# A change to a kernel

A Trainium2 kernel in Tile. Each change is traced through the code before it is run; then its result is given, and at the end why.

## The inputs

From the reference program:

~~~python
D_MODEL = 1024
BATCH = 1
SEQ = 128
DEPTH = 2
DEC_BATCH = 1
DEC_SEQ = 256
PAST_LEN = 128
GRID_W = 64
D_MIX = 1024
DIFF_HEADS = 4
DIFF_HD = 32
DIFF_VD = 64
LRU_W = 512
LRU_BLOCKS = 8
LRU_BW = 64
CONV_W = 4
CONV_LEFT = 2
LRU_C = 8.0
MLA_HEADS = 4
Q_RANK = 192
KV_RANK = 128
NOPE_DIM = 64
ROPE_DIM = 32
MLA_VD = 64
QK_DIM = 96
D_FF = 2816
N_MOD = 9
ROPE_BASE = 10000.0
Q_BLOCK = 128
EPS = 1e-6
SPLITS = [256, 256, 256, 512, 512, 192, 128, 32]
D_IN = 2144
kernel_name = "hybrid_diff_lru_mla_prefix_dit_step"
~~~

The reference program's inputs, by name, type and shape:

~~~text
x_prompt: float32 [1, 128, 1024]
x_sample: float32 [1, 256, 1024]
cache_diff_k: float32 [1, 2, 128, 4, 2, 32]
cache_diff_v: float32 [1, 2, 128, 4, 64]
cache_mla_ckv: float32 [1, 2, 128, 128]
cache_mla_krope: float32 [1, 2, 128, 32]
state_lru: float32 [1, 2, 2, 512]
c: float32 [1, 1024]
c_ctx: float32 [1024]
norm_g: float32 [2, 3, 1024]
w_ada: float32 [2, 1024, 9216]
b_ada: float32 [2, 9216]
w_ffn_in: float32 [2, 2, 1024, 5632]
w_ffn_out: float32 [2, 2, 2816, 1024]
w_in: float32 [2, 1024, 2144]
w_out: float32 [2, 1024, 1024]
diff_qk_norm: float32 [2, 2, 32]
diff_lambda: float32 [2, 4, 32]
diff_subln: float32 [2, 64]
lru_conv_w: float32 [2, 4, 512]
lru_conv_b: float32 [2, 512]
lru_w_gate: float32 [2, 2, 2, 8, 64, 64]
lru_b_gate: float32 [2, 2, 2, 512]
lru_lambda: float32 [2, 2, 512]
mla_cq_norm: float32 [2, 192]
mla_ckv_norm: float32 [2, 128]
mla_w_uq: float32 [2, 192, 384]
mla_w_ukv: float32 [2, 128, 512]
mla_qk_norm: float32 [2, 2, 96]
~~~

## The kernel

This version passes the check below. Parts that the changes do not touch are left out, as marked.

~~~python
import math
from contextlib import ExitStack
import numpy as np
import concourse.bass as bass
import concourse.tile as tile
from concourse import mybir
from concourse._compat import with_exitstack
F32 = mybir.dt.float32
F32R = mybir.dt.float32r
AF = mybir.ActivationFunctionType
ALU = mybir.AluOpType
AX = mybir.AxisListType
PSUM = bass.MemoryType.PSUM
P = 128
D = 1024
KD = 8
DFF = 2816
KF = 22
TC = 128
TL = 256
T = TC + TL
GAP = 3
TG = T + GAP
L0 = TC + GAP
# ... lines 25 to 30 stand in the diff
    AF.Silu: "silu",
    AF.Exp: "exp",
    AF.Sigmoid: "sigmoid",
    AF.Tanh: "sigmoid",
    AF.Sqrt: "sqrt",
    AF.Gelu_apprx_tanh: "gelu",
    AF.Abs_reciprocal_sqrt: "ars",
# ... lines 38 to 67 left out
def hybrid_step_kernel(
# ... lines 69 to 104 left out
    new_mla_ckv,
    new_mla_krope,
    new_state_lru,
):
    nc = tc.nc
    ctx.enter_context(nc.allow_non_contiguous_dma(reason="small strided parameter loads"))
    const = ctx.enter_context(tc.tile_pool(name="const", bufs=1))
# ... lines 112 to 118 stand in the diff
    phase = {"set": None, "cur": [], "prev": []}
    def act(out, in_, func, **kw):
        ins = nc.scalar.activation(out, in_, func, **kw)
        s = ACT_SET.get(func)
        if s is not None:
            if s != phase["set"]:
                phase["prev"] = phase["cur"]
                phase["cur"] = []
                phase["set"] = s
            for p in phase["prev"]:
                tc.add_manual_dep(ins.ins, p, no_sync, reason="activation table order")
            phase["cur"].append(ins.ins.name)
        return ins
    def S(name, shape=(P, T), dtype=F32):
        return sp.tile(list(shape), dtype, name=name, tag="S", padded_shape=None)
    def LT(name, shape=(P, T), dtype=F32):
        return sp.tile(list(shape), dtype, name=name, tag="L", bufs=20)
    TBUFS = {"ht": 3, "sq": 3, "y": 2, "v": 2, "rt": 1, "acc": 1}
# ... lines 137 to 143 stand in the diff
    def small(name, shape):
        return const.tile(list(shape), F32, name=name)
    mm = nc.tensor.matmul
    V = nc.vector
    kc0 = small("kc0", (P, 2 * P))
# ... lines 149 to 151 left out
    def cm(i, p0=0, p1=P, n0=0, n1=P):
        t, i = (kc0, i) if i < 2 else (kc1, i - 2)
        return t[p0:p1, i * P + n0 : i * P + n1]
    ident = cm(C_ID)
# ... lines 156 to 167 left out
    NG = 10
    G_DQ, G_DK, G_SUB, G_CQA, G_CQB, G_CKV, G_QN, G_QR, G_KN, G_KR = range(NG)
# ... lines 170 to 200 left out
        ps = PS("psv", "p1")
# ... lines 202 to 206 left out
    sc = small("sc", (P, KD, 32))
# ... lines 208 to 210 left out
    vC = [rows_to_cols(rowsC[0], 72, "vC0"), None]
    def g_norm(l, s):
        return vB[:, (l * 3 + s) * KD : (l * 3 + s) * KD + KD]
    mods = {}
    def new_mods(s):
        if s not in mods:
            md = mp.tile([P, 24, 2], F32, name="md", tag="md", bufs=6)
            am = mp.tile([P, KD, 2], F32, name="am", tag="am", bufs=6)
            mods[s] = (md, am)
        return mods[s]
    def ada_first(i):
        md, am = new_mods(0)
        bank = PS("ada0", "p1")
# ... lines 224 to 226 left out
                x = wp.tile([P, HALF_K, 256], F32, name="adax", tag="X")
# ... lines 228 to 242 left out
        sb = mp.tile([P, 512], F32, name="adasb", tag="adasb", bufs=1)
        nc.scalar.copy(sb[:, 0:P], bank[:, 0:P])
        ps = PS("psada", "p2")
        nc.tensor.transpose(ps[:, 0:P], sb[:, 0:P], ident)
        m = slice(2 * i, 2 * i + 2)
        V.tensor_tensor(
# ... lines 249 to 251 left out
            ALU.add,
        )
        V.scalar_tensor_tensor(
            am[:, m, :],
            md[:, KD + 2 * i : KD + 2 * i + 2, :],
            1.0,
            g_norm(0, 0)[:, m].unsqueeze(2).to_broadcast([P, 2, 2]),
# ... lines 259 to 334 stand in the diff
            nc.tensor.transpose(ps[:, t * P : (t + 1) * P], xtok[t][:, k * P : (k + 1) * P], ident)
        nc.scalar.copy(xT[:, k, :], ps[:, 0:T])
        square_acc(k)
    def split(src, name, shape=(P, T), pool=S, h_on_act=True):
        h = pool(name + "H", shape, F32R)
        lo = pool(name + "L", shape, F32R)
# ... lines 341 to 346 stand in the diff
            n = src.shape[1]
# ... lines 348 to 355 stand in the diff
        mm(out, wh, xl, start=False, stop=False)
        mm(out, wl, xh, start=False, stop=last)
    def rsqrt_newton(v_ps, n, scale, eps, z):
        if eps is not None:
            v = TT("v", "v")[:, 0:n]
            V.tensor_scalar(v, v_ps, scale, eps, op0=ALU.mult, op1=ALU.add)
            scale = 1.0
        else:
            v = v_ps
        y = TT("y", "y")[:, 0:n]
        act(y, v, AF.Abs_reciprocal_sqrt, scale=scale)
        act(z, y, AF.Square)
# ... lines 368 to 390 stand in the diff
        if not last:
            square_acc(k)
    def ffn_slab(s, f, q):
        win = w_ffn_in[s // 3, (s % 3) // 2]
        rows = slice(q * HALF_K * P, (q + 1) * HALF_K * P)
        return wslab(
            [(win[rows, f * P : (f + 1) * P], 0), (win[rows, DFF + f * P : DFF + (f + 1) * P], P)], HALF_K, 256
        )
    def ffn(s, hs, last, ready=None):
        l, i = divmod(s, 3)
        wout = w_ffn_out[l, i // 2]
        acts = []
        ready = ready or {}
        for f in range(KF):
            slabs = ready.get(f) or [ffn_slab(s, f, q) for q in range(2)]
            pg, pu = PS("pg", "pw"), PS("pu", "pw")
            for o, ps in ((0, pg), (P, pu)):
                for k in range(KD):
                    h, lo = slabs[k // HALF_K]
                    kk = k % HALF_K
                    mm3(ps[:, 0:T], h[:, kk, o : o + P], lo[:, kk, o : o + P], *hs[k], k == 0, k == KD - 1)
            sg = TT("sg", "ht")
# ... lines 413 to 435 stand in the diff
                    store_y(m + j)
    ytok = [None] * 3
    def store_y(k):
        ps = PS("psy", "p1")
        for t in range(3):
            nc.tensor.transpose(ps[:, t * P : (t + 1) * P], xT[:, k, t * P : (t + 1) * P], ident)
# ... lines 442 to 450 left out
    def rope_tail(dst, src):
        ps = PS("psr", "p2")
        mm(ps[:, 0:TL], cm(C_SW), src, start=True, stop=True)
        t = TT("rt", "rt", (P, TL))
        V.tensor_tensor(t, ps[:, 0:TL], sin_t, ALU.mult)
        V.tensor_tensor(dst, src, cos_t, ALU.mult)
        V.tensor_tensor(dst, dst, t, ALU.add)
    def head_norm(parts, n, g_n, g_r, outs):
        ps = PS("pss", "p1")
        order = (0, 1, 2)
        for i_, j in enumerate(order):
            t = TT("hsq", "sq")[:, 0:n]
            act(t, parts[j], AF.Square)
            mm(ps[:, 0:n], cm((C_N0, C_N1, C_B32)[j]), t, start=(i_ == 0), stop=(i_ == 2))
        r = rsqrt_newton(ps[:, 0:n], n, 1.0 / 96, EPS, t)
        V.scalar_tensor_tensor(outs[2], parts[2], g_r, r, ALU.mult, ALU.mult)
        for j in range(2):
            ps = PS("psb", "p1")
            mm(ps[:, 0:n], cm(C_R0 + j), r, start=True, stop=True)
            V.scalar_tensor_tensor(outs[j], parts[j], g_n, ps[:, 0:n], ALU.mult, ALU.mult)
    caches, ukvs = {}, {}
    def cache_prep(l):
        ukv = mp.tile([P, 512], F32, name="ukv", tag="ukv", bufs=1)
        wukv = mla_w_ukv[l].rearrange("r (h d) -> r h d", d=P)
        for a in range(2):
            nc.gpsimd.dma_start(
                ukv[:, a * 256 : (a + 1) * 256].rearrange("p (h d) -> p h d", h=4), wukv[:, :, a * 64 : (a + 1) * 64]
            )
        ukvs[l] = ukv
        cdk = mp.tile([P, 256], F32, name="cdk", tag="cdk", bufs=1)
        nc.gpsimd.dma_start(cdk, cache_diff_k[0, l].rearrange("t h c d -> t (h c d)"))
        va_c = mp.tile([P, 256], F32, name="va_c", tag="va_c", bufs=1)
        nc.gpsimd.dma_start(va_c, cache_diff_v[0, l].rearrange("t h d -> t (h d)"))
        cck = mp.tile([P, 256], F32, name="cck", tag="cck", bufs=1)
        nc.gpsimd.dma_start(cck[:, 0:P], cache_mla_ckv[0, l])
# ... lines 486 to 493 stand in the diff
            nc.tensor.transpose(pt[:, (2 + j) * P : (3 + j) * P], cck[:, j * P : (j + 1) * P], ident)
        cn = S("cn", (P, P))
        parts = [S("kcn", (P, P)) for _ in range(3)]
        for j in range(2):
            nc.scalar.copy(kA[j][:, TC:256], pt[:, j * P : (j + 1) * P])
        nc.scalar.copy(cn, pt[:, 2 * P : 3 * P])
        nc.scalar.copy(parts[2], pt[:, 3 * P : 4 * P])
        ps = PS("psk", "p2")
        for j in range(2):
            mm(ps[:, j * P : (j + 1) * P], ukv[:, j * P : (j + 1) * P], cn, start=True, stop=True)
        mm(ps[:, 256:512], cn, ukv[:, 256:512], start=True, stop=True)
        for j in range(2):
            nc.scalar.copy(parts[j], ps[:, j * P : (j + 1) * P])
        vc_c = mp.tile([P, 256], F32, name="vc_c", tag="vc_c", bufs=1)
        nc.scalar.copy(vc_c, ps[:, 256:512])
        head_norm(parts, P, gain(G_KN, l), gain(G_KR, l), parts)
        for h in range(4):
            nc.gpsimd.dma_start(kC[h][0:64, TC:256], parts[h // 2][64 * (h % 2) : 64 * (h % 2) + 64, :])
            nc.gpsimd.dma_start(kC[h][64:96, TC:256], parts[2][32 * h : 32 * h + 32, :])
        caches[l] = (kA, kC, parts[2], va_c, vc_c)
# ... lines 514 to 525 stand in the diff
            ncol = sum(b - a for a, b in cols)
            out = []
            for q in range(2):
                pieces, off = [], 0
                for a, b in cols:
                    pieces.append((W[rows(q), a:b], off))
                    off += b - a
                out.append(wslab(pieces, HALF_K, ncol))
            return out
        def proj(slabs, o, m):
            ps = PS("psw", "pw")
            for k in range(KD):
                h, lo = slabs[k // HALF_K]
                kk = k % HALF_K
                mm3(ps[0:m, 0:T], h[:, kk, o : o + m], lo[:, kk, o : o + m], *hs[k], k == 0, k == KD - 1)
            return ps
        kA, kC, kcr, va_c, vc_c = caches[l]
        ukv = ukvs[l]
# ... lines 544 to 546 left out
        uq = mp.tile([P, 2, 384], F32, name="uq", tag="uq", bufs=1)
        wuq = mla_w_uq[l].rearrange("r (h d) -> r h d", d=96)
        nc.gpsimd.memset(uq[64:96, 1, :], 0.0)
        for a, (r0, r1) in enumerate(((0, P), (P, 192))):
# ... lines 551 to 653 stand in the diff
            for j in range(2):
                ch = 2 * half + j
                ps = proj(sl, j * P, P)
                xp = S("xp", (P, TG + 3))
                V.memset(xp[:, 0:2], 0.0)
                V.memset(xp[:, 2 + TC : 2 + TC + 3], 0.0)
# ... lines 660 to 662 left out
                xc = LT("xc", (P, TG))
                def cw(jj):
                    q = (l * 4 + jj) * 4 + ch
                    return vA[:, q : q + 1]
                cb = vA[:, 32 + l * 4 + ch : 32 + l * 4 + ch + 1]
                act(xc, xp[:, 0:TG], AF.Identity, scale=cw(0), bias=cb)
# ... lines 669 to 675 stand in the diff
            for ch in chs:
                for dr in range(2):
                    gates = []
                    for g in range(2):
                        ps = PS("psg", "p1")
                        wi = (dr * 2 + g) * 4 + ch
# ... lines 682 to 699 left out
            for ch in chs:
                hsum = None
                for dr in range(2):
                    a, ix, nm = lru[ch, dr]
# ... lines 704 to 711 left out
                    V.tensor_tensor_scan(fl(hh[:, 0:TC]), fl(a[:, 0:TC]), fl(ix[:, 0:TC]), 0.0, ALU.mult, ALU.add)
                    V.tensor_tensor_scan(fl(hh[:, TC:T]), fl(a[:, L0:TG]), fl(ix[:, L0:TG]), h0, ALU.mult, ALU.add)
                    fin = 0 if dr else TC - 1
                    nc.gpsimd.tensor_copy(state_out[:, so : so + 1], hh[:, fin : fin + 1])
                    if hsum is None:
                        hsum = hh
# ... lines 718 to 723 stand in the diff
            ps = PS("psva", "pw")
            w0 = slice(t * P, (t + 1) * P)
            for k in range(KD):
                h, lo = sl[k // HALF_K]
                kk = k % HALF_K
                xh, xl = hs[k]
                o = ps[:, 0:256]
                mm(o, xh[:, w0], h[:, kk, :], start=(k == 0), stop=False)
                mm(o, xl[:, w0], h[:, kk, :], start=False, stop=False)
                mm(o, xh[:, w0], lo[:, kk, :], start=False, stop=(k == KD - 1))
            v = S("vA", (P, 256))
            nc.scalar.copy(v, ps[:, 0:256])
# ... lines 736 to 764 stand in the diff
            p_ = S("prob")
            act(p_[:, 0:n], ps[:, 0:n], AF.Exp, bias=st[:, 0, i : i + 1], accum_out=st[:, 1, i : i + 1])
            return p_[:, 0:n]
        def stat():
            return mp.tile([P, 3, 2], F32, name="st", tag="st", bufs=8)
        oA = [S("oA") for _ in range(2)]
# ... lines 771 to 797 left out
        def unit_pv(prob, v_, dst, h, qt, k0, k1):
            nk = k1 - k0
# ... lines 800 to 802 left out
            pt = S("pT")
# ... lines 804 to 806 left out
            for kt in range(nk):
                mm(
                    po_[q, 0:P],
                    v_[k0 + kt][:, 64 * h : 64 * h + 64],
                    pt[:, kt * P : (kt + 1) * P],
                    start=(kt == 0),
                    stop=(kt == nk - 1),
                )
            V.tensor_copy(dst[q, qt * P : (qt + 1) * P], po_[q, 0:P])
# ... lines 816 to 825 stand in the diff
            prev.append((fn(h, *q), h, q))
# ... lines 827 to 833 stand in the diff
        o_as = []
        for j in range(2):
            sq = TT("sq", "sq")
            act(sq, oA[j], AF.Square)
            ps = PS("pss", "p1")
            mm(ps[:, 0:T], cm(C_B64), sq, start=True, stop=True)
# ... lines 840 to 865 stand in the diff
        hs += [mod_chunk(0, 2 * i, r), mod_chunk(0, 2 * i + 1, r)]
        if i in (0, 2):
            for f in range(2):
                ready[f].append(ffn_slab(0, f, i // 2))
    vC[1] = rows_to_cols(rowsC[1], 72, "vC1")
# ... lines 871 to 876 left out
    def gain(kind, l, p0=0, p1=P):
        return vG[p0:p1, kind * DEPTH + l : kind * DEPTH + l + 1]
# ... lines 879 to 885 left out
    act(e_, e_, AF.Exp, scale=-1.0)
    V.tensor_scalar(s_, e_, 2.0, None, op0=ALU.add)
# ... lines 888 to 899 left out
    V.tensor_scalar(u_half, su, 4.0, None, op0=ALU.mult)
# ... lines 901 to 907 left out
    V.reduce_sum(ls, prod, axis=AX.X)
    act(ls, ls, AF.Exp)
    V.tensor_tensor(neglam, ls[:, :, 1], ls[:, :, 0], ALU.subtract)
    lam_init = [0.8 - 0.6 * math.exp(-0.3 * l) for l in range(DEPTH)]
    for l in range(DEPTH):
        V.tensor_scalar(neglam[:, l : l + 1], neglam[:, l : l + 1], -lam_init[l], None, op0=ALU.add)
        V.tensor_scalar(gain(G_SUB, l), gain(G_SUB, l), 1.0 - lam_init[l], None, op0=ALU.mult)
# ... lines 915 to 924 stand in the diff
            ffn(s, hs, s == NS - 1, ready if s == 0 else None)
    ps = PS("pso", "p1")
    nc.tensor.transpose(ps[0:16, 0:P], state_out, ident)
    so = S("so", (P, P))
# ... lines 929 to 945 left out
def kernel(**inputs):
# ... lines 947 to 950 left out
    for name in _INS:
        a = np.ascontiguousarray(inputs[name])
        arrays[f"in_{name}_dram"] = a
        args.append(
            nc.dram_tensor(f"in_{name}_dram", a.shape, mybir.dt.from_np(a.dtype), kind="ExternalInput").ap()
        )
    arrays["in_consts_dram"] = shape_constants()
    args.append(
        nc.dram_tensor("in_consts_dram", arrays["in_consts_dram"].shape, F32, kind="ExternalInput").ap()
    )
    for i, shape in enumerate(_OUTS):
        args.append(nc.dram_tensor(f"out_{i}_dram", shape, F32, kind="ExternalOutput").ap())
# ... lines 963 to 966 left out
~~~

## The check

Each version is built for the chip and then run in the instruction-level simulator with its race detector on. The run must end, and the outputs must be finite and agree with the reference within bounds. A version can fail by a data race, a semaphore race, a deadlock, NaN or inf, wrong values, a read of memory that it has not written, or a refusal by the build. The simulator fills memory that was never written with NaN and refuses most reads of bytes that still belong to an earlier tile. Tile gives a tile its slot at its first write; tiles of one tag take their slots in the order in which the code first writes them, while other ready work may be reordered; a deadlock over slots is found when the kernel is built.

## Change 1, to the kernel above

~~~diff
--- before.py
+++ after.py
@@ -25,6 +25,9 @@
 EPS = 1e-6
 DEPTH = 2
 HALF_K = 4
+ADA_F = {0: (20, 12), 2: (20, 12), 3: (20, 12), 5: (8, 0)}
+ADA_E = {1: 2, 2: 0, 3: 0, 4: 2, 5: 2}
+ADA_M = (14, 6)
 C_ID, C_ONE, C_B32, C_B64, C_SW, C_R0, C_R1, C_N0, C_N1, C_O64, C_RK = range(11)
 N_CMAT = 11
 ACT_SET = {
@@ -112,7 +115,7 @@
     wp = ctx.enter_context(tc.tile_pool(name="wp", bufs=5))
     sp = ctx.enter_context(tc.tile_pool(name="sp", bufs=34))
     tp = ctx.enter_context(tc.tile_pool(name="tp", bufs=2))
-    kp = ctx.enter_context(tc.tile_pool(name="kp", bufs=6))
+    kp = ctx.enter_context(tc.tile_pool(name="kp", bufs=3))
     mp = ctx.enter_context(tc.tile_pool(name="mp", bufs=2))
     pp = ctx.enter_context(tc.tile_pool(name="pp", bufs=1, space=PSUM))
     no_sync = mybir.DependencyInfo(mybir.DependencyClass.NoSync, mybir.DependencyReason.DATA)
@@ -137,7 +140,7 @@
     def TT(name, tag, shape=(P, T)):
         return tp.tile(list(shape), F32, name=name, tag=tag, bufs=TBUFS[tag])
     def K5(name):
-        return kp.tile([P, 512], F32, name=name, tag="K")
+        return kp.tile([P, 2, 512], F32, name=name, tag="K")
     PBUFS = {"pw": 4, "p1": 2, "p2": 1, "pa": 1}
     def PS(name, tag):
         return pp.tile([P, 512], F32, name=name, tag=tag, bufs=PBUFS[tag])
@@ -259,76 +262,106 @@
             ALU.add,
             ALU.mult,
         )
-    def ada_steps(s):
+    def ada_group(s, p, on_dve):
         l, i = divmod(s, 3)
         md, am = new_mods(s)
-        base = i * 3 * D
-        half = 0.5 if i != 1 else 1.0
-        def finish(bank, n, m0):
-            nt = n // P
-            sb = mp.tile([P, 512], F32, name="adasb", tag="adasb", bufs=1)
-            nc.scalar.copy(sb[:, 0:n], bank[:, 0:n])
-            ps = PS("psada", "p2")
-            for t in range(nt):
-                nc.tensor.transpose(ps[:, t * P : (t + 1) * P], sb[:, t * P : (t + 1) * P], ident)
-            src = ps[:, 0:n].rearrange("p (t j c) -> p j t c", t=nt, j=4, c=32)[:, :, :, 0:2]
-            nm = 4 * nt
-            bias = vC[l][:, i * 24 + m0 : i * 24 + m0 + nm]
-            V.tensor_tensor(
-                md[:, m0 : m0 + nm, :].rearrange("p (j t) c -> p j t c", t=nt),
-                src,
-                bias.rearrange("p (j t) -> p j t", t=nt).unsqueeze(3).to_broadcast([P, 4, nt, 2]),
-                ALU.add,
-            )
-        if s:
-            bank = PS("adaps", "pa")
-            for k in range(KD):
-                for h in range(2):
-                    x = wp.tile([P, 1024], F32, name="adax", tag="X")
-                    nc.sync.dma_start(x, w_ada[l, k * P : (k + 1) * P, base + h * 1024 : base + (h + 1) * 1024])
-                    for j in range(2):
-                        q = 32 * (2 * h + j)
-                        mm(bank[q : q + 32, :], sc[:, k, :], x[:, j * 512 : (j + 1) * 512], start=(k == 0), stop=(k == KD - 1))
-                    yield
-            finish(bank, 512, 0)
-            V.scalar_tensor_tensor(
-                am, md[:, KD : 2 * KD, :], 1.0, g_norm(l, i).unsqueeze(2).to_broadcast([P, KD, 2]), ALU.add, ALU.mult
-            )
-            yield
-        bank = PS("adaps", "pa")
+        c0 = (i * 3 + p) * D
+        m = slice(KD * p, KD * p + KD)
+        bias = vC[l][:, i * 24 + KD * p : i * 24 + KD * p + KD]
+        accs = [K5(f"ada{c}") for c in range(2)] if on_dve else None
+        bank = None if on_dve else PS("adaps", "pa")
         for k in range(KD):
             x = wp.tile([P, 1024], F32, name="adax", tag="X")
-            nc.sync.dma_start(x, w_ada[l, k * P : (k + 1) * P, base + 2048 : base + 3072])
-            for j in range(4):
-                mm(bank[32 * j : 32 * j + 32, 0:256], sc[:, k, :], x[:, j * 256 : (j + 1) * 256], start=(k == 0), stop=(k == KD - 1))
+            nc.sync.dma_start(x, w_ada[l, k * P : (k + 1) * P, c0 : c0 + D])
+            if on_dve:
+                x = x.rearrange("p (h n) -> p h n", h=2)
+                for c in range(2):
+                    w = sc[:, k, c : c + 1]
+                    if k == 0:
+                        ins = V.tensor_scalar(accs[c], x, w, None, op0=ALU.mult)
+                    else:
+                        ins = V.scalar_tensor_tensor(accs[c], x, w, accs[c], ALU.mult, ALU.add)
+                    if norm_last["dve"] is not None:
+                        behind(ins, norm_last["dve"])
+            else:
+                for q in range(4):
+                    ins = mm(
+                        bank[32 * q : 32 * q + 32, 0:256],
+                        sc[:, k, :],
+                        x[:, q * 256 : (q + 1) * 256],
+                        start=(k == 0),
+                        stop=(k == KD - 1),
+                    )
+                    if norm_last["pe"] is not None:
+                        behind(ins, norm_last["pe"])
             yield
-        finish(bank, 256, 16)
-        if half != 1.0:
-            V.tensor_scalar(md[:, 16:24, :], md[:, 16:24, :], half, None, op0=ALU.mult)
-        yield
-    ada = {"s": 0, "gen": ada_steps(0)}
-    def ada_step(n=1):
-        for _ in range(n):
-            if ada["gen"] is None:
-                return
-            try:
-                next(ada["gen"])
-            except StopIteration:
-                ada["s"] += 1
-                ada["gen"] = ada_steps(ada["s"]) if ada["s"] < 3 * DEPTH else None
-    def ada_until(s):
-        while ada["gen"] is not None and ada["s"] < s:
-            ada_step()
+        n = 512 if on_dve else 256
+        if on_dve:
+            bank = PS("adaps", "p2")
+            for q in range(4):
+                mm(bank[32 * q : 32 * q + 32, :], cm(C_ONE, n1=32), accs[q // 2][:, q % 2, :], start=True, stop=True)
+        sb = mp.tile([P, 512], F32, name="adasb", tag="adasb", bufs=1)
+        nc.scalar.copy(sb[:, 0:n], bank[:, 0:n])
+        ps = PS("psada", "p2")
+        nt = n // P
+        for t in range(nt):
+            nc.tensor.transpose(ps[:, t * P : (t + 1) * P], sb[:, t * P : (t + 1) * P], ident)
+        if on_dve:
+            src = ps.rearrange("p (t c j x) -> p j t c x", t=4, c=2, j=2)[:, :, :, :, 0]
+        else:
+            src = ps[:, 0:n].rearrange("p (t j c) -> p j t c", t=nt, j=4, c=32)[:, :, :, 0:2]
+        nj = KD // nt
+        V.tensor_tensor(
+            md[:, m, :].rearrange("p (j t) c -> p j t c", t=nt),
+            src,
+            bias.rearrange("p (j t) -> p j t", t=nt).unsqueeze(3).to_broadcast([P, nj, nt, 2]),
+            ALU.add,
+        )
+        if p == 1:
+            V.scalar_tensor_tensor(
+                am, md[:, m, :], 1.0, g_norm(l, i).unsqueeze(2).to_broadcast([P, KD, 2]), ALU.add, ALU.mult
+            )
+        if p == 2 and i != 1:
+            V.tensor_scalar(md[:, m, :], md[:, m, :], 0.5, None, op0=ALU.mult)
+    def behind(ins, first):
+        tc.add_manual_dep(ins.ins, first.ins.name, no_sync, reason="order on the engine")
+    norm_last = {"dve": None, "pe": None}
+    class Stream:
+        def __init__(self, groups):
+            self.groups, self.gen, self.k = list(groups), None, 0
+        def step(self, n=1, on_dve=False):
+            for _ in range(n):
+                if self.gen is None:
+                    if not self.groups:
+                        return
+                    self.gen, self.k = ada_group(*self.groups[0], on_dve), 0
+                next(self.gen)
+                self.k += 1
+                if self.k == KD:
+                    next(self.gen, None)
+                    self.gen = None
+                    self.groups.pop(0)
+        def finish(self):
+            while self.gen is not None:
+                self.step()
+        def until(self, s, p):
+            while any(g <= (s, p) for g in self.groups):
+                self.step()
+    ada = Stream([(0, 2)] + [(s, p) for s in range(1, 3 * DEPTH) for p in range(3)])
     xT = small("xT", (P, KD, T))
     acc = {"t": None}
     def square_acc(k):
         if k == 0:
             acc["t"] = TT("acc", "acc")
             act(acc["t"], xT[:, 0, :], AF.Square)
+            acc["sq"] = [acc["t"]]
+            return
+        sq = TT("sq", "sq")
+        act(sq, xT[:, k, :], AF.Square)
+        if k < KD - 2:
+            V.scalar_tensor_tensor(acc["t"], sq, EPS * 8.0 / (KD - 3), acc["t"], ALU.add, ALU.add)
         else:
-            sq = TT("sq", "sq")
-            act(sq, xT[:, k, :], AF.Square)
-            V.scalar_tensor_tensor(acc["t"], sq, EPS * 8.0 / 7.0, acc["t"], ALU.add, ALU.add)
+            acc["sq"].append(sq)
     for k in range(KD):
         ps = PS("psx", "pw")
         for t in range(3):
@@ -341,6 +374,9 @@
         nc.scalar.copy(h, src)
         V.tensor_tensor(lo, src, h.bitcast(F32), ALU.subtract)
         return h, lo
+    edge = {"act": None, "dve": None, "n": 0}
+    EDGE_FREE = 2
+    EDGE_K = 3
     def wslab(pieces, nk, ncol):
         x = wp.tile([P, HALF_K, 256], F32, name="wx", tag="X")
         for src, off in pieces:
@@ -348,8 +384,15 @@
             nc.sync.dma_start(x[:, 0:nk, off : off + n], src.rearrange("(k p) n -> p k n", p=P))
         h = wp.tile([P, HALF_K, 256], F32R, name="wh", tag="H", bufs=4)
         lo = wp.tile([P, HALF_K, 256], F32R, name="wl", tag="L", bufs=4)
-        nc.scalar.copy(h[:, 0:nk, 0:ncol], x[:, 0:nk, 0:ncol])
-        V.tensor_tensor(lo[:, 0:nk, 0:ncol], x[:, 0:nk, 0:ncol], h[:, 0:nk, 0:ncol].bitcast(F32), ALU.subtract)
+        i0 = nc.scalar.copy(h[:, 0:nk, 0:ncol], x[:, 0:nk, 0:ncol])
+        i1 = V.tensor_tensor(lo[:, 0:nk, 0:ncol], x[:, 0:nk, 0:ncol], h[:, 0:nk, 0:ncol].bitcast(F32), ALU.subtract)
+        if edge["act"] is not None:
+            if edge["n"] >= EDGE_FREE:
+                behind(i0, edge["act"])
+                behind(i1, edge["dve"])
+            edge["n"] += 1
+            if edge["n"] == 4:
+                edge["act"] = None
         return h, lo
     def mm3(out, wh, wl, xh, xl, first, last):
         mm(out, wh, xh, start=first, stop=False)
@@ -368,23 +411,40 @@
         V.scalar_tensor_tensor(z, v, -0.5 * scale, z, ALU.mult, ALU.mult)
         V.scalar_tensor_tensor(y, z, 1.5, y, ALU.add, ALU.mult)
         return y
-    def norm_stat():
+    def load_table(func):
+        act(tab, tab, func)
+    tab = small("tab", (P, 1))
+    V.memset(tab, 1.0)
+    def norm_stat(s):
         ps = PS("psn", "p1")
-        mm(ps[:, 0:T], cm(C_ONE), acc["t"], start=True, stop=True)
+        for n_, sq in enumerate(acc["sq"]):
+            norm_last["pe"] = mm(ps[:, 0:T], cm(C_ONE), sq, start=(n_ == 0), stop=(n_ == len(acc["sq"]) - 1))
+        if s:
+            ada.step(ADA_E[s])
         return rsqrt_newton(ps[:, 0:T], T, 1.0 / D, None, acc["t"])
+    SEG = ((0, slice(0, TC)), (1, slice(TC, T)))
     def mod_chunk(s, k, r):
         md, am = mods[s]
+        pool = S
         t = TT("ht", "ht")
-        V.tensor_tensor(t, xT[:, k, :], r, ALU.mult)
-        for j, sl in ((0, slice(0, TC)), (1, slice(TC, T))):
-            act(t[:, sl], t[:, sl], AF.Identity, scale=am[:, k, j : j + 1], bias=md[:, k, j : j + 1])
-        return split(t, "h")
+        h, lo = pool("hH", (P, T), F32R), pool("hL", (P, T), F32R)
+        for j, sl in SEG:
+            V.scalar_tensor_tensor(t[:, sl], xT[:, k, sl], am[:, k, j : j + 1], r[:, sl], ALU.mult, ALU.mult)
+        for j, sl in SEG:
+            i0 = act(h[:, sl], t[:, sl], AF.Identity, bias=md[:, k, j : j + 1])
+        for j, sl in SEG:
+            norm_last["dve"] = V.scalar_tensor_tensor(
+                lo[:, sl], t[:, sl], md[:, k, j : j + 1], h[:, sl].bitcast(F32), ALU.add, ALU.subtract
+            )
+        if k == EDGE_K:
+            edge.update(act=i0, dve=norm_last["dve"], n=0)
+        return h, lo
     def norm_mod(s):
-        r = norm_stat()
+        r = norm_stat(s)
         return [mod_chunk(s, k, r) for k in range(KD)]
     def residual(ps, k, s, last):
         md, _ = mods[s]
-        for j, sl in ((0, slice(0, TC)), (1, slice(TC, T))):
+        for j, sl in SEG:
             V.scalar_tensor_tensor(
                 xT[:, k, sl], ps[:, sl], md[:, 16 + k, j : j + 1], xT[:, k, sl], ALU.mult, ALU.add
             )
@@ -413,23 +473,37 @@
             act(sg, pg[:, 0:T], AF.Silu)
             V.tensor_tensor(sg, sg, pu[:, 0:T], ALU.mult)
             acts.append(split(sg, "a", pool=LT if f < 10 else S))
-            if s == 0:
-                if f >= 2:
-                    ada_step(2 if f < 16 else 1)
-            elif f == 1:
-                ada_step(6)
-        if s == 0:
-            ada_until(2)
+            if f >= 2:
+                n = ADA_F[s][0]
+                ada.step(n * (f - 1) // (KF - 2) - n * (f - 2) // (KF - 2), True)
+        if not last:
+            load_table(AF.Abs_reciprocal_sqrt)
+        ada.until(s, 2)
+        slot = 0
         for m in range(0, KD, 2):
             p2 = [PS("po0", "pw"), PS("po1", "pw")]
-            for k0 in range(0, KF, HALF_K):
-                nk = min(HALF_K, KF - k0)
+            parts = [(k0, min(HALF_K, KF - k0)) for k0 in range(0, KF, HALF_K)]
+            if m == KD - 2:
+                parts = parts[-1:] + parts[:-1]
+            for n_, (k0, nk) in enumerate(parts):
                 h, lo = wslab([(wout[k0 * P : (k0 + nk) * P, m * P : (m + 2) * P], 0)], nk, 256)
+                n = ADA_F[s][1]
+                ada.step(min(n, n * (slot + 1) // 16) - min(n, n * slot // 16), True)
+                slot += 1
                 for j in range(2):
                     for kk in range(nk):
-                        k = k0 + kk
                         w0 = slice(j * P, (j + 1) * P)
-                        mm3(p2[j][:, 0:T], h[:, kk, w0], lo[:, kk, w0], *acts[k], k == 0, k == KF - 1)
+                        mm3(
+                            p2[j][:, 0:T],
+                            h[:, kk, w0],
+                            lo[:, kk, w0],
+                            *acts[k0 + kk],
+                            n_ == 0 and kk == 0,
+                            n_ == len(parts) - 1 and kk == nk - 1,
+                        )
+            if m == KD - 4 and s % 3 == 0:
+                ada.finish()
+                cache_prep(l)
             for j in range(2):
                 residual(p2[j], m + j, s, last)
                 if last:
@@ -486,8 +560,10 @@
         nc.gpsimd.dma_start(cck[:, P : P + 32], cache_mla_krope[0, l])
         for r in range(1, 4):
             nc.scalar.copy(cck[:, P + 32 * r : P + 32 * r + 32], cck[:, P : P + 32])
-        kA = [K5("kA") for _ in range(2)]
-        kC = [K5("kC") for _ in range(4)]
+        ka2 = K5("kA")
+        kA = [ka2[:, j, :] for j in range(2)]
+        kc4 = [K5("kC") for _ in range(2)]
+        kC = [kc4[h // 2][:, h % 2, :] for h in range(4)]
         pt = PS("pst", "p2")
         for j in range(2):
             nc.tensor.transpose(pt[:, j * P : (j + 1) * P], cdk[:, j * P : (j + 1) * P], ident)
@@ -514,12 +590,6 @@
     def mixer(l, hs):
         s = l * 3 + 1
         W = w_in[l]
-        fill = {"done": 0.0, "left": 0.0}
-        def ada_fill(share):
-            fill["left"] += share * (62 if l == 0 else 26)
-            while fill["left"] >= 1.0:
-                ada_step()
-                fill["left"] -= 1.0
         def rows(q):
             return slice(q * HALF_K * P, (q + 1) * HALF_K * P)
         def in_slabs(cols):
@@ -551,103 +621,6 @@
             n = r1 - r0
             nc.gpsimd.dma_start(uq[0:n, a, 0:256].rearrange("p (h d) -> p h d", h=4), wuq[r0:r1, :, 0:64])
             nc.gpsimd.dma_start(uq[0:n, a, 256:384].rearrange("p (h d) -> p h d", h=4), wuq[r0:r1, :, 64:96])
-        qA = []
-        for qk in range(2):
-            sl = in_slabs([(256 * qk, 256 * qk + 256)])
-            for j in range(2):
-                ps = proj(sl, j * P, P)
-                sq = TT("sq", "sq")
-                act(sq, ps[:, 0:T], AF.Square)
-                ps2 = PS("pss", "p1")
-                mm(ps2[:, 0:T], cm(C_B32), sq, start=True, stop=True)
-                r = rsqrt_newton(ps2[:, 0:T], T, 1.0 / 32, EPS, sq)
-                if qk == 0:
-                    q = S("qA")
-                    V.scalar_tensor_tensor(q, ps[:, 0:T], gain(G_DQ, l), r, ALU.mult, ALU.mult)
-                    rope_tail(q[:, TC:T], q[:, TC:T])
-                    qA.append(q)
-                else:
-                    kk = kA[j]
-                    V.scalar_tensor_tensor(kk[:, 0:TC], ps[:, 0:TC], gain(G_DK, l), r[:, 0:TC], ALU.mult, ALU.mult)
-                    V.scalar_tensor_tensor(kk[:, 256:512], ps[:, TC:T], gain(G_DK, l), r[:, TC:T], ALU.mult, ALU.mult)
-                    rope_tail(kk[:, 256:512], kk[:, 256:512])
-                    pt = PS("pst", "p2")
-                    nc.tensor.transpose(pt[:, 0:P], kk[:, 0:TC], ident)
-                    ko = S("ko", (P, P))
-                    nc.scalar.copy(ko, pt[:, 0:P])
-                    nc.gpsimd.dma_start(
-                        new_diff_k[0, l].rearrange("t h c d -> t (h c d)")[:, j * P : (j + 1) * P], ko
-                    )
-            ada_fill(0.05)
-        sl = in_slabs([(1792, 1920), (1984, 2112)])
-        sl2 = in_slabs([(1920, 1984), (2112, 2144)])
-        ps_a = proj(sl, 0, P)
-        cqa, cqb = S("cqa"), S("cqb")
-        nc.scalar.copy(cqa, ps_a[:, 0:T])
-        ps_b = proj(sl2, 0, 96)
-        nc.scalar.copy(cqb[0:96, :], ps_b[0:96, 0:T])
-        sqa, sqb = TT("sq", "sq"), TT("sq", "sq")
-        act(sqa, cqa, AF.Square)
-        act(sqb[0:96, :], cqb[0:96, :], AF.Square)
-        ps2 = PS("pss", "p1")
-        mm(ps2[:, 0:T], cm(C_ONE), sqa, start=True, stop=False)
-        mm(ps2[:, 0:T], cm(C_O64, 0, 96), sqb[0:96, :], start=False, stop=True)
-        r = rsqrt_newton(ps2[:, 0:T], T, 1.0 / 192, EPS, sqa)
-        V.scalar_tensor_tensor(cqa, cqa, gain(G_CQA, l), r, ALU.mult, ALU.mult)
-        ps_r = PS("psk", "p2")
-        mm(ps_r[:, 0:T], cm(C_RK, 0, 96), cqb[0:96, :], start=True, stop=True)
-        krr = S("krr")
-        nc.scalar.copy(krr, ps_r[:, 0:T])
-        pt = PS("pst", "p2")
-        nc.tensor.transpose(pt[:, 0:32], cqb[64:96, 0:TC], cm(C_ID, 64, 96, 64, 96))
-        co = S("co", (P, 160))
-        nc.scalar.copy(co[:, P : P + 32], pt[:, 0:32])
-        V.scalar_tensor_tensor(cqb[0:64, :], cqb[0:64, :], gain(G_CQB, l, 0, 64), r[0:64, :], ALU.mult, ALU.mult)
-        ps_k = proj(sl, P, P)
-        sq = TT("sq", "sq")
-        act(sq, ps_k[:, 0:T], AF.Square)
-        ps2 = PS("pss", "p1")
-        mm(ps2[:, 0:T], cm(C_ONE), sq, start=True, stop=True)
-        r = rsqrt_newton(ps2[:, 0:T], T, 1.0 / P, EPS, sq)
-        ckvn = S("ckvn")
-        V.scalar_tensor_tensor(ckvn, ps_k[:, 0:T], gain(G_CKV, l), r, ALU.mult, ALU.mult)
-        ada_fill(0.05)
-        qC = [S(f"qC{j}") for j in range(3)]
-        for j in range(3):
-            ps = PS("psq", "p2")
-            w0 = slice(j * P, (j + 1) * P)
-            mm(ps[:, 0:T], uq[:, 0, w0], cqa, start=True, stop=False)
-            mm(ps[:, 0:T], uq[0:96, 1, w0], cqb[0:96, :], start=False, stop=True)
-            nc.scalar.copy(qC[j], ps[:, 0:T])
-        head_norm(qC, T, gain(G_QN, l), gain(G_QR, l), qC)
-        rope_tail(qC[2][:, TC:T], qC[2][:, TC:T])
-        pt = PS("pst", "p2")
-        nc.tensor.transpose(pt[:, 0:P], ckvn[:, 0:TC], ident)
-        nc.scalar.copy(co[:, 0:P], pt[:, 0:P])
-        nc.gpsimd.dma_start(new_mla_ckv[0, l], co[:, 0:P])
-        nc.gpsimd.dma_start(new_mla_krope[0, l], co[:, P : P + 32])
-        kn = [S("kn0"), S("kn1"), krr]
-        for j in range(2):
-            ps = PS("psk", "p2")
-            mm(ps[:, 0:T], ukv[:, j * P : (j + 1) * P], ckvn, start=True, stop=True)
-            nc.scalar.copy(kn[j], ps[:, 0:T])
-        head_norm(kn, T, gain(G_KN, l), gain(G_KR, l), kn)
-        rope_tail(kn[2][:, TC:T], kn[2][:, TC:T])
-        for h in range(4):
-            for d0, d1, src in (
-                (0, 64, kn[h // 2][64 * (h % 2) : 64 * (h % 2) + 64]),
-                (64, 96, kn[2][32 * h : 32 * h + 32]),
-            ):
-                nc.gpsimd.dma_start(kC[h][d0:d1, 0:TC], src[:, 0:TC])
-                nc.gpsimd.dma_start(kC[h][d0:d1, 256:512], src[:, TC:T])
-        vC_ = []
-        for t in range(3):
-            ps = PS("psv", "p2")
-            mm(ps[:, 0:256], ckvn[:, t * P : (t + 1) * P], ukv[:, 256:512], start=True, stop=True)
-            v = S("vC", (P, 256))
-            nc.scalar.copy(v, ps[:, 0:256])
-            vC_.append(v)
-        vC_.insert(1, vc_c)
         xcs = []
         for half in range(2):
             sl = in_slabs([(768 + 256 * half, 1024 + 256 * half)])
@@ -669,7 +642,6 @@
                 for jj in range(1, 4):
                     V.scalar_tensor_tensor(xc, xp[:, jj : jj + TG], cw(jj), xc, ALU.mult, ALU.add)
                 xcs.append(xc)
-            ada_fill(0.05)
         lru = {}
         for half in range(2):
             chs = (2 * half, 2 * half + 1)
@@ -718,6 +690,14 @@
                     else:
                         V.tensor_tensor(hsum, hsum, hh, ALU.add)
                 lru[ch] = hsum
+        gelus = []
+        for half in range(2):
+            sl = in_slabs([(1280 + 256 * half, 1536 + 256 * half)])
+            for j in range(2):
+                ps = proj(sl, j * P, P)
+                g = S("gb")
+                nc.scalar.copy(g, ps[:, 0:T])
+                gelus.append(g)
         sl = in_slabs([(512, 768)])
         vA_ = []
         for t in range(3):
@@ -736,29 +716,113 @@
             vA_.append(v)
         nc.gpsimd.dma_start(new_diff_v[0, l].rearrange("t h d -> t (h d)"), vA_[0])
         vA_.insert(1, va_c)
-        ada_fill(0.05)
-        gelus = []
-        for half in range(2):
-            sl = in_slabs([(1280 + 256 * half, 1536 + 256 * half)])
-            for j in range(2):
-                ps = proj(sl, j * P, P)
-                g = S("gb")
-                nc.scalar.copy(g, ps[:, 0:T])
-                gelus.append(g)
-            ada_fill(0.05)
         o_b = []
         for ch in range(4):
             g = gelus[ch]
             act(g, g, AF.Gelu_apprx_tanh)
             V.tensor_tensor(lru[ch], lru[ch], g, ALU.mult)
-            o_b.append(split(lru[ch], "ob"))
+            o_b.append(split(lru[ch], "ob", pool=LT))
+        sl = in_slabs([(1792, 1920), (1984, 2112)])
+        sl2 = in_slabs([(1920, 1984), (2112, 2144)])
+        ps_a = proj(sl, 0, P)
+        cqa, cqb = S("cqa"), S("cqb")
+        nc.scalar.copy(cqa, ps_a[:, 0:T])
+        ps_b = proj(sl2, 0, 96)
+        nc.scalar.copy(cqb[0:96, :], ps_b[0:96, 0:T])
+        sqa, sqb = TT("sq", "sq"), TT("sq", "sq")
+        act(sqa, cqa, AF.Square)
+        act(sqb[0:96, :], cqb[0:96, :], AF.Square)
+        ps2 = PS("pss", "p1")
+        mm(ps2[:, 0:T], cm(C_ONE), sqa, start=True, stop=False)
+        mm(ps2[:, 0:T], cm(C_O64, 0, 96), sqb[0:96, :], start=False, stop=True)
+        r = rsqrt_newton(ps2[:, 0:T], T, 1.0 / 192, EPS, sqa)
+        V.scalar_tensor_tensor(cqa, cqa, gain(G_CQA, l), r, ALU.mult, ALU.mult)
+        ps_r = PS("psk", "p2")
+        mm(ps_r[:, 0:T], cm(C_RK, 0, 96), cqb[0:96, :], start=True, stop=True)
+        krr = S("krr")
+        nc.scalar.copy(krr, ps_r[:, 0:T])
+        pt = PS("pst", "p2")
+        nc.tensor.transpose(pt[:, 0:32], cqb[64:96, 0:TC], cm(C_ID, 64, 96, 64, 96))
+        co = S("co", (P, 160))
+        nc.scalar.copy(co[:, P : P + 32], pt[:, 0:32])
+        V.scalar_tensor_tensor(cqb[0:64, :], cqb[0:64, :], gain(G_CQB, l, 0, 64), r[0:64, :], ALU.mult, ALU.mult)
+        ps_k = proj(sl, P, P)
+        sq = TT("sq", "sq")
+        act(sq, ps_k[:, 0:T], AF.Square)
+        ps2 = PS("pss", "p1")
+        mm(ps2[:, 0:T], cm(C_ONE), sq, start=True, stop=True)
+        r = rsqrt_newton(ps2[:, 0:T], T, 1.0 / P, EPS, sq)
+        ckvn = S("ckvn")
+        V.scalar_tensor_tensor(ckvn, ps_k[:, 0:T], gain(G_CKV, l), r, ALU.mult, ALU.mult)
+        qC = [S(f"qC{j}") for j in range(3)]
+        for j in range(3):
+            ps = PS("psq", "p2")
+            w0 = slice(j * P, (j + 1) * P)
+            mm(ps[:, 0:T], uq[:, 0, w0], cqa, start=True, stop=False)
+            mm(ps[:, 0:T], uq[0:96, 1, w0], cqb[0:96, :], start=False, stop=True)
+            nc.scalar.copy(qC[j], ps[:, 0:T])
+        head_norm(qC, T, gain(G_QN, l), gain(G_QR, l), qC)
+        rope_tail(qC[2][:, TC:T], qC[2][:, TC:T])
+        pt = PS("pst", "p2")
+        nc.tensor.transpose(pt[:, 0:P], ckvn[:, 0:TC], ident)
+        nc.scalar.copy(co[:, 0:P], pt[:, 0:P])
+        nc.gpsimd.dma_start(new_mla_ckv[0, l], co[:, 0:P])
+        nc.gpsimd.dma_start(new_mla_krope[0, l], co[:, P : P + 32])
+        kn = [S("kn0"), S("kn1"), krr]
+        for j in range(2):
+            ps = PS("psk", "p2")
+            mm(ps[:, 0:T], ukv[:, j * P : (j + 1) * P], ckvn, start=True, stop=True)
+            nc.scalar.copy(kn[j], ps[:, 0:T])
+        head_norm(kn, T, gain(G_KN, l), gain(G_KR, l), kn)
+        rope_tail(kn[2][:, TC:T], kn[2][:, TC:T])
+        for h in range(4):
+            for d0, d1, src in (
+                (0, 64, kn[h // 2][64 * (h % 2) : 64 * (h % 2) + 64]),
+                (64, 96, kn[2][32 * h : 32 * h + 32]),
+            ):
+                nc.gpsimd.dma_start(kC[h][d0:d1, 0:TC], src[:, 0:TC])
+                nc.gpsimd.dma_start(kC[h][d0:d1, 256:512], src[:, TC:T])
+        vC_ = []
+        for t in range(3):
+            ps = PS("psv", "p2")
+            mm(ps[:, 0:256], ckvn[:, t * P : (t + 1) * P], ukv[:, 256:512], start=True, stop=True)
+            v = S("vC", (P, 256))
+            nc.scalar.copy(v, ps[:, 0:256])
+            vC_.append(v)
+        vC_.insert(1, vc_c)
+        qA = []
+        for qk in range(2):
+            sl = in_slabs([(256 * qk, 256 * qk + 256)])
+            for j in range(2):
+                ps = proj(sl, j * P, P)
+                sq = TT("sq", "sq")
+                act(sq, ps[:, 0:T], AF.Square)
+                ps2 = PS("pss", "p1")
+                mm(ps2[:, 0:T], cm(C_B32), sq, start=True, stop=True)
+                r = rsqrt_newton(ps2[:, 0:T], T, 1.0 / 32, EPS, sq)
+                if qk == 0:
+                    q = LT("qA")
+                    V.scalar_tensor_tensor(q, ps[:, 0:T], gain(G_DQ, l), r, ALU.mult, ALU.mult)
+                    rope_tail(q[:, TC:T], q[:, TC:T])
+                    qA.append(q)
+                else:
+                    kk = kA[j]
+                    V.scalar_tensor_tensor(kk[:, 0:TC], ps[:, 0:TC], gain(G_DK, l), r[:, 0:TC], ALU.mult, ALU.mult)
+                    V.scalar_tensor_tensor(kk[:, 256:512], ps[:, TC:T], gain(G_DK, l), r[:, TC:T], ALU.mult, ALU.mult)
+                    rope_tail(kk[:, 256:512], kk[:, 256:512])
+                    pt = PS("pst", "p2")
+                    nc.tensor.transpose(pt[:, 0:P], kk[:, 0:TC], ident)
+                    ko = LT("ko", (P, P))
+                    nc.scalar.copy(ko, pt[:, 0:P])
+                    nc.gpsimd.dma_start(
+                        new_diff_k[0, l].rearrange("t h c d -> t (h c d)")[:, j * P : (j + 1) * P], ko
+                    )
         QT = ((0, 0, 1), (1, 1, 4), (2, 1, 4))
         qm = {}
         def mask_heads(j):
             for r_ in range(4):
-                mq = S("qm")
-                nc.gpsimd.memset(mq, 0.0)
-                nc.gpsimd.dma_start(mq[32 * r_ : 32 * r_ + 32, :], qA[j][32 * r_ : 32 * r_ + 32, :])
+                mq = LT("qm")
+                V.tensor_scalar(mq, qA[j], cm(C_B32, n0=32 * r_, n1=32 * r_ + 1), None, op0=ALU.mult)
                 qm[j, r_] = mq
         def softmax(ps, n, i, st):
             V.reduce_max(st[:, 0, i : i + 1], ps[:, 0:n], axis=AX.X, negate=True)
@@ -816,10 +880,25 @@
         mask_heads(0)
         for h in range(4):
             t = S("qh")
-            nc.gpsimd.dma_start(t[0:64, :], qC[h // 2][64 * (h % 2) : 64 * (h % 2) + 64, :])
-            nc.gpsimd.dma_start(t[64:96, :], qC[2][32 * h : 32 * h + 32, :])
+            nc.sync.dma_start(t[0:64, :], qC[h // 2][64 * (h % 2) : 64 * (h % 2) + 64, :])
+            nc.sync.dma_start(t[64:96, :], qC[2][32 * h : 32 * h + 32, :])
             qh[h] = t
         mask_heads(1)
+        wo = w_out[l]
+        def out_pair(m, chunks, ops, last):
+            p2 = [PS("po0", "pw"), PS("po1", "pw")]
+            cols = slice(m * P, (m + 2) * P)
+            where = []
+            for k0, n in chunks:
+                sl = wslab([(wo[k0 * P : (k0 + n) * P, cols], 0)], n, 256)
+                where += [(sl, q) for q in range(n)]
+            for n_, ((h, lo), kk) in enumerate(where):
+                for j in range(2):
+                    w0 = slice(j * P, (j + 1) * P)
+                    mm3(p2[j][:, 0:T], h[:, kk, w0], lo[:, kk, w0], *ops[n_], n_ == 0, n_ == len(where) - 1)
+            for j in range(2):
+                residual(p2[j], m + j, s, not last)
+        ada.until(s, 2)
         units = [(unit_a, h, q) for h in range(4) for q in QT] + [(unit_c, h, q) for h in range(4) for q in QT]
         prev = []
         for n_, (fn, h, q) in enumerate(units):
@@ -827,7 +906,9 @@
             if len(prev) > 2:
                 a_, h_, q_ = prev.pop(0)
                 unit_pv(*a_, h_, *q_)
-            ada_fill(0.02)
+            if n_ % 6 == 3:
+                out_pair(n_ // 6 * 2, [(2, 4)], o_b, False)
+            ada.step(ADA_M[l] * (n_ + 1) // len(units) - ADA_M[l] * n_ // len(units))
         for a_, h_, q_ in prev:
             unit_pv(*a_, h_, *q_)
         o_cs = [split(o, "oc") for o in o_c]
@@ -840,26 +921,10 @@
             r = rsqrt_newton(ps[:, 0:T], T, 1.0 / 64, EPS, sq)
             V.scalar_tensor_tensor(oA[j], oA[j], gain(G_SUB, l), r, ALU.mult, ALU.mult)
             o_as.append(split(oA[j], "oa"))
-        ada_until(s + 2)
-        wo = w_out[l]
-        order = [2, 3, 4, 5, 6, 7, 0, 1]
-        ops = o_as + o_b + o_cs
         for m in range(0, KD, 2):
-            p2 = [PS("po0", "pw"), PS("po1", "pw")]
-            cols = slice(m * P, (m + 2) * P)
-            first = wslab([(wo[2 * P : 6 * P, cols], 0)], 4, 256)
-            h2 = wslab([(wo[6 * P : 8 * P, cols], 0)], 2, 256)
-            h3 = wslab([(wo[0 : 2 * P, cols], 0)], 2, 256)
-            where = [(first, q) for q in range(4)] + [(h2, 0), (h2, 1), (h3, 0), (h3, 1)]
-            for n_, k in enumerate(order):
-                (h, lo), kk = where[n_]
-                for j in range(2):
-                    w0 = slice(j * P, (j + 1) * P)
-                    mm3(p2[j][:, 0:T], h[:, kk, w0], lo[:, kk, w0], *ops[k], n_ == 0, n_ == KD - 1)
-            for j in range(2):
-                residual(p2[j], m + j, s, False)
+            out_pair(m, [(6, 2), (0, 2)], o_cs + o_as, True)
     NS = 3 * DEPTH
-    r = norm_stat()
+    r = norm_stat(0)
     hs, ready = [], {0: [], 1: []}
     for i in range(4):
         ada_first(i)
@@ -915,10 +980,8 @@
     state_out = small("state_out", (P, 16))
     for s in range(NS):
         if s:
-            ada_until(s + 1)
+            ada.until(s, 1)
             hs = norm_mod(s)
-        if s % 3 == 0:
-            cache_prep(s // 3)
         if s % 3 == 1:
             mixer(s // 3, hs)
         else:
~~~

### Trace

1. The hunks, in order.
- Constants `ADA_F`, `ADA_E`, `ADA_M`: step counts for the ada stream.
- `kp` goes from 6 slots to 3. `K5` becomes `[P,2,512]`, still 12 KiB per partition.
- `ada_group` and `Stream` replace `ada_steps`. The DVE path takes two tag-K tiles and banks from "p2". The PE path takes "pa".
- `square_acc` keeps `sq` of k=6 and k=7 for the matmul.
- `wslab` gains NoSync edges.
- `load_table` and `tab` are new. `norm_stat(s)` runs three matmuls. `mod_chunk` is rewritten.
- `ffn`: new step counts, a rotated last pair, and `cache_prep` moved inside.
- `cache_prep`: kA and kC become views of three K tiles.
- `mixer`: blocks are reordered, some tiles move to tag "L", `mask_heads` moves to DVE, `out_pair` is new.
- Main loop: `ada.until(s, 1)`.

2. Does a DVE group ever hold K slots while kA and kC live? The group list is (0,2),(1,0),…,(5,2), which is 16 groups of 8 steps, 128 in all. A group's mode is fixed at its first step.
- ffn0: 20+12=32 steps on DVE cover (0,2),(1,0),(1,1),(1,2). The second phase reaches 12 steps at slot 15. `m == KD-4` ends at slot 17, where `finish` finds nothing open and `cache_prep(0)` takes all 3 K slots. Slots 18–23 add `min(12,..)-min(12,..)` = 0.
- `norm_stat(1)`: 2 steps open (2,0) on PE. The mixer's 14 steps complete (2,0) and (2,1), total 48.
- ffn2: 32 steps on DVE, starting at f=2, cover (2,2),(3,0),(3,1),(3,2), total 80. The last reads of kA and kC are in the mixer, earlier in the code.
- ffn3: 32 steps cover (4,0),(4,1),(4,2),(5,0), total 112. `cache_prep(1)` follows.
- `norm_stat(4)` 2 steps plus mixer 6 steps finish (5,1) on PE, total 120.
- `norm_stat(5)`: 2 steps open (5,2) on PE. ffn5's steps finish it after 6 more, the rest return on the empty list.
No group with `accs` overlaps the caches. Consecutive DVE groups need 2 slots each out of 3, and a group's `accs` are read by its four matmuls before the next group begins.

3. Are the mods written before they are read? `norm_mod(s)` needs (s,0),(s,1). These finish at totals 24, 48, 72, 96 and 120, each before its stage by step 2. `residual` needs (s,2), forced by `ada.until(s, 2)` in both `ffn` and `mixer`. For s=0, `ada_first` writes `md` rows 0–15 and `am`. `md` has 6 slots for 6 stages. `vC[1]` is set before the main loop, and `norm_stat(0)` takes no step.

4. DVE-path indices. `accs[c][p,h,n]` = Σ_k `sc[p,k,c]`·x[p,512h+n]. The matmul for quadrant q uses `accs[q // 2][:, q % 2, :]`, so c=q//2 and h=q%2, and the 32 ones-columns replicate the partition sum. After transpose t, `ps[p, 128t+r]` holds quadrant r//32 at n=128t+p, with r=64c+32j+x. That matches `(t c j x)` with x=32. The feature chunk is 4j+t, matching `(j t)` with t=4 and nj=2. The PE path is the old 256-column form with chunk 2j+t. The gate factor 0.5 is kept for i≠1.

5. PSUM. The four DVE-path matmuls write different quadrants of one bank, each with `start=True`. The Trainium skill (PSUM — Partial Sum Buffer) states that groups in different quadrants are independent, and all four share row tile 0. "p2" has one slot: `bank` is released by `nc.scalar.copy(sb…)`, then `psada` takes the slot. No p2 tile is open at a step, since steps fall between slabs in `ffn`. The PE path's "pa" bank stays open across steps, and only `ada_group` uses that tag in the printed lines. `out_pair` takes 2 of the 4 "pw" banks and releases them in `residual`. The tags of the score banks are left out.

6. The norm statistic. EPS is added for k=1..5, five times EPS·8/5, which gives 8·EPS per partition. Times 128 and divided by 1024 that is EPS. Tag "sq" has 3 slots. At k=6 and k=7 two stay live until `norm_stat`. Is a third live? `cache_prep` at m=4 runs before `residual` of k=4,5, and `head_norm` frees its `hsq` tiles by itself. In the mixer, `out_pair(..., False)` passes `not last` = True, so it does no `square_acc`. The final calls do, with k=0..7, after the `oA` norm. `rsqrt_newton` overwrites `acc["t"]` as z, and Tile orders that after the matmul's read.

7. `mod_chunk`. t = x·am·r, h = round(t+md), lo = (t+md)−h, which is the same value as before. `nc.scalar.copy(h, src)` already writes F32R on ScalarE, and DVE already writes F32R in `split`. All operands start at partition 0.

8. Can the NoSync edges form a cycle? `behind(ins, first)` has the argument order of `act`, with the later instruction first. Each target precedes it in the code. A direct slot cycle would need a target that waits on a slot held by the delayed instruction. The targets need "ht", S and "p1" tiles, while the delayed instructions hold X, K or pa tiles or `wslab`'s H and L tiles. For s=0 the edge is set at i=1. The slabs at i=2 are n=0 and n=1 and are free, and the f=2 slabs go behind chunk 3. The four `ready` slabs fill the H and L tags (4 slots) and are consumed at f=0,1. The `adax` tiles in X are consumed at their own step.

9. `load_table`. `tab` is memset to 1.0, and 1/√1 stays 1.0 on every call.

10. `ffn` output. `parts` has six slabs, the last with nk=2. For m=6 the order begins with (20,2). `start` falls on n_=0, kk=0 and `stop` on the last part (16,4), per bank. All 22 chunks are covered.

11. Moved `cache_prep`. It takes 4 S tiles. Live S tiles are acts f≥10, 24 of them, plus 4, giving 28 ≤ 34. `gain` and `vG` are defined before the main loop. Columns TC:256 of kA and kC are written here, 0:TC and 256:512 in the mixer, all before the units.

12. Mixer slots. `hs` now lives until the last projection, holding 16 S slots.
- Tag L (20): o_b 8, qA 2, ko 2 short-lived, qm 8, total 20. `xc` and the gate tiles are consumed earlier in the code.
- S around the MLA block: hs 16, vA 3, cqa, cqb, krr, co, ckvn 5, qC 3, kn 2, vC 3. That is at most 32, with several already freed.
- S at the gelus: hs 16, gelus 4, vA 3, and 4 `hsum` if those are S tiles, 27. `cache_prep`'s `parts[2]` may add one.
- The pools of `a`, `ix`, `hh` are left out. The o_b splits into L begin only after all scans.
- In the units: vA 3, vC 3, qh 4, outputs 4 and probs fit once hs is freed.

13. `mask_heads`. Column 32r of `C_B32` serves as a [P,1] scalar. The matmul with `1.0/32` uses it as block ones, so it is 1 on block r and 0 elsewhere. `qA` is finite on all partitions, so the mask is exact. The `qh` DMAs are F32 to F32 with no cast, legal on SP.

14. The split output projection. n_=3,9,15,21 give m=0,2,4,6 with chunks 2–5 against `o_b`. The final pass pairs chunks 6,7 with `o_cs` and 0,1 with `o_as`. The residual is linear in `ps`. xT is not read between the two passes, because `hs` holds copies.

15. Weighing. No printed line yields a certain fault. A slot deadlock in tags L or S, tied to the omitted LRU lines, is the possible one, followed by a builder refusal. The riskiest new access is the ada accumulators sharing tag K with the caches. It is closed by the counts of step 2 and by `ada.finish()` before `cache_prep(l)`. The forecast is a pass.

Verdict before the run: it passes the check (chance of passing: 70 in 100).

### Result

The version passed the check.

## Why change 1 passed

A near version deadlocked:

~~~text
DeadlockException: Deadlock detected!
Tile va_c_9920 (needed by I-9921, InstDMACopy from kernel.py::550) is waiting for a slot of tag 'va_c' (without tag= or offset=, a tile's tag is its name) of pool 'mp' (bufs=1); all of that tag's slots are held by va_c_2422.
Tile adaps_3484 (needed by I-3487, InstMatmult from kernel.py::284) is waiting for a slot of tag 'pa' of pool 'pp' (bufs=1); all of that tag's slots are held by adaps_3212.
Tile wx_4297 (needed by I-4298, InstDMACopy from kernel.py::384) is waiting for a slot of tag 'X' of pool 'wp' (bufs=5); all of that tag's slots are held by adax_3485, adax_3729, adax_3801, adax_3901, adax_4291.
[cut]
~~~

From that version to this one (the hunks that bear on the fault; 19 others are left out):

~~~diff
--- before.py
+++ after.py
@@ -26,7 +26,7 @@
 DEPTH = 2
 HALF_K = 4
-ADA_F = {0: (2, 1, 2), 2: (2, 1, 2), 3: (2, 1, 2), 5: (0, 0, 0)}
-ADA_M = (16, 0)
-ADA_E = {1: 3, 2: 3, 3: 2, 4: 4, 5: 4}
+ADA_F = {0: (20, 12), 2: (20, 12), 3: (20, 12), 5: (8, 0)}
+ADA_E = {1: 2, 2: 0, 3: 0, 4: 2, 5: 2}
+ADA_M = (14, 6)
 C_ID, C_ONE, C_B32, C_B64, C_SW, C_R0, C_R1, C_N0, C_N1, C_O64, C_RK = range(11)
 N_CMAT = 11
@@ -345,8 +348,5 @@
             while any(g <= (s, p) for g in self.groups):
                 self.step()
-    edge_ada = Stream([(3, 2), (5, 2)], after=True)
-    ada = Stream(
-        [(0, 2)] + [(s, p) for s in range(1, 3 * DEPTH) for p in range(3) if (s, p) not in edge_ada.groups]
-    )
+    ada = Stream([(0, 2)] + [(s, p) for s in range(1, 3 * DEPTH) for p in range(3)])
     xT = small("xT", (P, KD, T))
     acc = {"t": None}
@@ -421,5 +421,5 @@
             norm_last["pe"] = mm(ps[:, 0:T], cm(C_ONE), sq, start=(n_ == 0), stop=(n_ == len(acc["sq"]) - 1))
         if s:
-            edge_ada.step(ADA_E[s])
+            ada.step(ADA_E[s])
         return rsqrt_newton(ps[:, 0:T], T, 1.0 / D, None, acc["t"])
     SEG = ((0, slice(0, TC)), (1, slice(TC, T)))
@@ -582,10 +591,4 @@
         s = l * 3 + 1
         W = w_in[l]
-        fill = {"left": 0.0}
-        def ada_fill(share):
-            fill["left"] += share * ADA_M[l]
-            while fill["left"] >= 1.0:
-                ada.step()
-                fill["left"] -= 1.0
         def rows(q):
             return slice(q * HALF_K * P, (q + 1) * HALF_K * P)
~~~

The weak place is tag "pa": `PBUFS` gives it one slot, and a PE group keeps `PS("adaps", "pa")` through all eight steps. This version holds because `norm_stat` calls `ada.step(ADA_E[s])` on the single `Stream`, whose `step` opens a group only `if self.gen is None`. Two "pa" banks are never open together. The earlier kernel had the same protection from its single `ada` generator.

The near version added `edge_ada = Stream([(3, 2), (5, 2)], after=True)`. `norm_stat(1)` opened (3,2) on PE for 3 steps, and its other 5 came at s=2 and s=3 (3 and 2). In between, `ada_fill` called `ada.step()` and opened a second PE group; which group it was depends on that version's `ffn` step lines, which are not printed.

The message fits. `adaps_3484`, the second group's bank, waits for "pa", held by `adaps_3212`, likely (3,2). Its matmuls cannot start, so five `adax` tiles fill tag "X" and `wx_4297` gets no slot. The mixer stalls and never reaches the steps that free the bank. The `va_c` wait is likely downstream.

The rule comes from the code and the message: a tile keeps its slot until its last access, so a one-slot tag allows one open holder. That deadlock was found at build and gave no program. This version on a chip: not run.

The trace in hindsight. The forecast was right. Step 2 decided it: totals 32, 48, 80, 112, 120, 128 recount correctly and show groups running one after another. Step 5 saw the "pa" bank stay open but never named `if self.gen is None` as its guard, and step 15 called tag K the riskiest new access and named L or S, not "pa", as the possible slot deadlock.

Step 5 is false in "steps fall between slabs in `ffn`": 20 steps (14+6) fall in the mixer's unit loop and 6 in `norm_stat`; (2,0), (2,1) and (5,1) finish among the units and take `psada` from "p2" there.

Steps 5 and 12 rested on left-out unit and LRU lines, step 13 on an inferred `C_B32`. The pass settles the L, S and "p2" slot doubts and the refusal doubt.

To carry over. When a generator holds a tile across `yield` and is stepped from several places, check for each one-slot tag that no second holder is first written before the code reaches the first holder's last access. List every call site of the step, not only those in one function.
